# A change to a kernel

A Trainium2 kernel in Tile. Each change is traced through the code before it is run; then its result is given, and at the end why.

## The inputs

From the reference program:

~~~python
D_MODEL = 2048
BATCH = 1
SEQ = 256
DEPTH = 1
RET_HEADS = 8
RET_HEAD_DIM = 256
D_RET = RET_HEADS * RET_HEAD_DIM
CONV_GROUPS = 8
D_CONV = D_MODEL
CONV_WIDTH = 3
D_FF = 5632
CHUNK = 128
ROPE_BASE = 10000.0
EPS = 1e-6
N_BRANCHES = 2
IN_COLS = 4 * D_RET + 3 * D_CONV + N_BRANCHES * D_MODEL
kernel_name = "hybrid_retention_shortconv_convffn_adaln"
_drawn_inputs = setup_inputs
def setup_inputs(seed: int = 0) -> dict:
    key = jax.random.key(seed)
    ks = jax.random.split(key, 20)
    f32 = jnp.float32
    def nrm(k, shape, fan_in):
        return jax.random.normal(k, shape, f32) * (fan_in ** -0.5)
    x = jax.random.normal(ks[0], (BATCH, SEQ, D_MODEL), f32)
    c = jax.random.normal(ks[1], (BATCH, D_MODEL), f32)
    positions = jnp.broadcast_to(jnp.arange(SEQ, dtype=jnp.int32)[None, :], (BATCH, SEQ))
    return {
        "x": x,
        "c": c,
        "positions": positions,
        "norm1_g": 1.0 + 0.02 * jax.random.normal(ks[2], (DEPTH, D_MODEL), f32),
        "norm2_g": 1.0 + 0.02 * jax.random.normal(ks[3], (DEPTH, D_MODEL), f32),
        "w_ada": nrm(ks[4], (DEPTH, D_MODEL, 6 * D_MODEL), D_MODEL),
        "b_ada": 0.02 * jax.random.normal(ks[5], (DEPTH, 6 * D_MODEL), f32),
        "w_in": nrm(ks[6], (DEPTH, D_MODEL, IN_COLS), D_MODEL),
        "b_gate": 0.02 * jax.random.normal(ks[7], (DEPTH, N_BRANCHES * D_MODEL), f32),
        "w_sc": nrm(ks[8], (DEPTH, CONV_WIDTH, D_CONV), CONV_WIDTH),
        "w_ret_o": nrm(ks[9], (DEPTH, D_RET, D_MODEL), D_RET),
        "w_conv_o": nrm(ks[10], (DEPTH, D_CONV, D_MODEL), D_CONV),
        "w_mix_o": nrm(ks[11], (DEPTH, D_MODEL, D_MODEL), D_MODEL),
        "w_up": nrm(ks[12], (DEPTH, D_MODEL, D_FF), D_MODEL),
        "w_gate": nrm(ks[13], (DEPTH, D_MODEL, D_FF), D_MODEL),
        "w_ffconv": nrm(ks[14], (DEPTH, CONV_WIDTH, D_FF), CONV_WIDTH),
        "b_ffconv": 0.02 * jax.random.normal(ks[15], (DEPTH, D_FF), f32),
        "w_down": nrm(ks[16], (DEPTH, D_FF, D_MODEL), D_FF),
        "final_g": 1.0 + 0.02 * jax.random.normal(ks[17], (D_MODEL,), f32),
    }
def setup_inputs(seed=0):
    import zlib
    import numpy as np
    out = dict(_drawn_inputs(seed))
    spreads = {}
    factors = {'norm2_g': 4.788, 'b_gate': 8.0, 'b_ffconv': 8.0, 'final_g': 2.821}
    for name, (base, spread) in spreads.items():
        noise = np.random.default_rng([zlib.crc32(name.encode()), seed]).standard_normal(out[name].shape)
        drawn = base * np.exp(spread * noise) if base else spread * noise
        out[name] = __import__('jax').numpy.asarray(drawn.astype(out[name].dtype))
    for name, factor in factors.items():
        out[name] = (out[name] * factor).astype(out[name].dtype)
    return out
~~~

## The kernel

This version passes the check below.

~~~python
from contextlib import ExitStack
import numpy as np
import concourse.bass as bass
import concourse.tile as tile
from concourse import mybir
from concourse.masks import make_identity
from concourse._compat import with_exitstack
F32 = mybir.dt.float32
F32R = mybir.dt.float32r
I32 = mybir.dt.int32
BF16 = mybir.dt.bfloat16
AF = mybir.ActivationFunctionType
ALU = mybir.AluOpType
P = 128
S = 256
D = 2048
DFF = 5632
H = 8
KT = D // P
CB = 512
UK = 2
EPS = 1e-6
ROPE_BASE = 10000.0
INV_2PI_96 = 0xA2F9836E4E441529FC2757D1 >> 2
LOAD_AHEAD = 9
PREP_AHEAD = 2
IN_PSUM = (0,)
EARLY = "qk"
WHOLE = (1,)
ADA_QK, ADA_RET, ADA_CONV = 16, 21, 36
@with_exitstack
def tile_trunk_block(
    ctx: ExitStack,
    tc: tile.TileContext,
    x, c, positions, norm1_g, norm2_g, w_ada, b_ada, w_in, b_gate, w_sc,
    w_ret_o, w_conv_o, w_mix_o, w_up, w_gate, w_ffconv, b_ffconv, w_down,
    final_g, inv_freq, decay, out,
):
    nc = tc.nc
    x, positions, out = x[0], positions, out[0]
    w_ada, b_ada, w_in, b_gate, w_sc = w_ada[0], b_ada, w_in[0], b_gate[0], w_sc[0]
    w_ret_o, w_conv_o, w_mix_o = w_ret_o[0], w_conv_o[0], w_mix_o[0]
    w_up, w_gate, w_down = w_up[0], w_gate[0], w_down[0]
    w_ffconv, b_ffconv = w_ffconv[0], b_ffconv[0]
    const = ctx.enter_context(tc.tile_pool(name="const", bufs=1))
    big = ctx.enter_context(tc.tile_pool(name="big", bufs=14))
    wpool = ctx.enter_context(tc.tile_pool(name="wpool", bufs=3))
    work = ctx.enter_context(tc.tile_pool(name="work", bufs=5))
    small = ctx.enter_context(tc.tile_pool(name="small", bufs=3))
    ps_acc = ctx.enter_context(tc.tile_pool(name="ps_acc", bufs=6, space=bass.MemoryType.PSUM))
    ps_misc = ctx.enter_context(tc.tile_pool(name="ps_misc", bufs=2, space=bass.MemoryType.PSUM))
    serial = [0]
    def nm(s):
        serial[0] += 1
        return f"{s}_{serial[0]}"
    def acc_bank():
        return ps_acc.tile([P, 512], F32, tag="acc", name=nm("acc"))
    def misc_bank():
        return ps_misc.tile([P, 512], F32, tag="misc", name=nm("misc"))
    def blk8(name, shape, dtype):
        return big.tile(shape, dtype, tag="b8", name=nm(name))
    def w4(name, shape):
        return work.tile(shape, F32, tag="w4", name=nm(name))
    def act_blocks(name, n):
        return [blk8(name, [P, 4, 2, S], F32R) for _ in range(n)]
    def split(src, dst):
        nc.scalar.copy(dst[:, :, 0, :], src)
        nc.vector.tensor_tensor(
            dst[:, :, 1, :], src, dst[:, :, 0, :].bitcast(F32), op=ALU.subtract
        )
    ident = const.tile([P, P], F32, name="ident")
    make_identity(nc, ident)
    ones = const.tile([P, P], F32, name="ones")
    nc.gpsimd.memset(ones, 1.0)
    mhalf = const.tile([P, 8], F32, name="mhalf")
    nc.gpsimd.memset(mhalf, -0.5)
    warm = const.tile([P, 1], F32, name="warm")
    nc.vector.memset(warm, 0.0)
    nc.scalar.activation(warm, warm, AF.Sigmoid)
    x_tok = blk8("x_tok0", [P, D], F32), blk8("x_tok1", [P, D], F32)
    vec0 = w4("vec0", [P, P])
    nc.sync.dma_start(vec0[0:16, :], c[0].rearrange("(r k) -> r k", k=P))
    pos_i = small.tile([P, S], I32, tag="sb", name="pos_i")
    nc.sync.dma_start(pos_i, positions.to_broadcast([P, S]))
    ivf = const.tile([P, 1], F32, name="ivf")
    nc.sync.dma_start(ivf, inv_freq)
    for t in range(2):
        nc.sync.dma_start(x_tok[t], x[t * P:(t + 1) * P, :])
    def turned(vec, n, dst):
        pt = misc_bank()
        nc.tensor.transpose(pt[:, :n], vec[:n, :], ident[:n, :n])
        nc.vector.tensor_copy(dst, pt[:, :n])
        return dst
    c_raw = turned(vec0, 16, const.tile([P, KT], F32, name="c_raw"))
    c_act = const.tile([P, KT], F32, name="c_act")
    nc.scalar.activation(c_act, c_raw, AF.Sigmoid)
    nc.vector.tensor_mul(c_act, c_act, c_raw)
    cos_t = const.tile([P, S], F32, name="cos_t")
    sin_t = const.tile([P, S], F32, name="sin_t")
    def rotary_tables():
        magic = 1.5 * 2.0 ** 23
        parts = [float((INV_2PI_96 >> (84 - 12 * j)) & 0xFFF) * 2.0 ** (-12 * j - 12) for j in range(5)]
        v = nc.vector
        room = blk8("rotary", [P, 8, S], F32)
        ang, a_lo, turn, prod, near = (room[:, i, :] for i in range(5))
        v.tensor_copy(ang, pos_i)
        v.tensor_scalar_mul(ang, ang, ivf[:, 0:1])
        a_hi = small.tile([P, S], F32R, tag="ahi", bufs=1, name="a_hi")
        v.tensor_copy(a_hi, ang)
        v.tensor_sub(a_lo, ang, a_hi.bitcast(F32))
        def fraction(t):
            v.tensor_scalar(near, t, magic, magic, op0=ALU.add, op1=ALU.subtract)
            v.tensor_sub(t, t, near)
        first = True
        for a, whole, n in ((a_hi.bitcast(F32), 3, 5), (a_lo, 2, 4)):
            for j in range(n):
                if j < whole:
                    t = turn if first else prod
                    v.tensor_scalar_mul(t, a, parts[j])
                    fraction(t)
                    if not first:
                        v.tensor_add(turn, turn, prod)
                    first = False
                else:
                    v.scalar_tensor_tensor(turn, a, parts[j], turn, op0=ALU.mult, op1=ALU.add)
        fraction(turn)
        two_pi = 6.283185
        nc.scalar.activation(sin_t, turn, AF.Sin, scale=two_pi)
        v.tensor_scalar_add(turn, turn, 0.25)
        fraction(turn)
        nc.scalar.activation(cos_t, turn, AF.Sin, scale=two_pi)
    rotary_tables()
    def columns(rows, name):
        vec = w4(name, [P, P])
        r0 = 0
        for src in rows:
            v = src.rearrange("(r k) -> r k", k=P)
            nc.gpsimd.dma_start(vec[r0:r0 + v.shape[0], :], v)
            r0 += v.shape[0]
        dst = const.tile([P, r0], F32, name=name + "_t")
        return vec, r0, dst
    NF = DFF // P
    vec1 = columns([norm1_g[0], b_ada[0, 0:2 * D], norm2_g[0], b_ada[0, 3 * D:5 * D]], "vec1")
    vec2 = columns([b_gate, w_sc[0], w_sc[1], w_sc[2]], "vec2")
    vt1, vt2 = turned(*vec1), turned(*vec2)
    vt3 = turned(*columns([w_ffconv[0], w_ffconv[1]], "vec3"))
    vt4 = turned(*columns([w_ffconv[2], b_ffconv], "vec4"))
    n1, bias_sh1, bias_sc1 = vt1[:, 0:16], vt1[:, 16:32], vt1[:, 32:48]
    n2, bias_sh2, bias_sc2 = vt1[:, 48:64], vt1[:, 64:80], vt1[:, 80:96]
    bgate, wsc = vt2[:, 0:32], vt2[:, 32:80]
    wff0, wff1, wff2, bff = vt3[:, 0:NF], vt3[:, NF:2 * NF], vt4[:, 0:NF], vt4[:, NF:2 * NF]
    def rstd_of(parts, n, width, name):
        r = small.tile([P, 8], F32, tag="rstd", name=nm(name))
        nc.vector.tensor_scalar(r[:, :n], parts, 1.0 / width, EPS, op0=ALU.mult, op1=ALU.add)
        nc.gpsimd.tensor_tensor(r[:, :n], r[:, :n], mhalf[:, :n], op=ALU.pow)
        return r
    def sumsq(src, acc_col):
        junk = small.tile([P, 512], BF16, tag="junk", bufs=1, name=nm("junk"))
        n = src.shape[-1]
        nc.scalar.activation(junk[:, :n], src, AF.Square, accum_out=acc_col)
    ss_x = const.tile([P, 2, 4], F32, name="ss_x")
    diag = [w4("diag", [P, P]) for _ in range(2)]
    for t in range(2):
        for q in range(4):
            sumsq(x_tok[t][:, q * 512:(q + 1) * 512], ss_x[:, t, q:q + 1])
        ss_t = small.tile([P, 1], F32, tag="ss2", name=nm("ss_x2"))
        nc.vector.tensor_reduce(ss_t, ss_x[:, t], axis=mybir.AxisListType.X, op=ALU.add)
        r_x = rstd_of(ss_t, 1, D, "r_x")
        nc.vector.tensor_scalar_mul(diag[t], ident, r_x[:, 0:1])
    x_t = [blk8("x_t", [P, 8, S], F32) for _ in range(2)]
    for g in range(8):
        pt = misc_bank()
        for t in range(2):
            for k in range(2):
                kt = 2 * g + k
                nc.tensor.matmul(
                    pt[:, k * S + t * P:k * S + (t + 1) * P],
                    lhsT=x_tok[t][:, kt * P:(kt + 1) * P], rhs=diag[t], start=True, stop=True,
                )
        nc.scalar.copy(x_t[g // 4][:, 2 * (g % 4):2 * (g % 4) + 2, :].rearrange("p k s -> p (k s)"), pt)
    a1 = const.tile([P, KT], F32, name="a1")
    b1 = const.tile([P, KT], F32, name="b1")
    a2 = const.tile([P, KT], F32, name="a2")
    b2 = const.tile([P, KT], F32, name="b2")
    xn1 = act_blocks("xn1", 4)
    units = []
    later = []
    now = [0]
    def after(n, fn):
        later.append([now[0] + n, fn])
    class Call:
        def __init__(self, run=None, load=None):
            self.fn = {"run": run, "load": load}
        def load(self):
            if self.fn["load"]:
                self.fn["load"]()
        def prep(self):
            pass
        def run(self):
            if self.fn["run"]:
                self.fn["run"]()
    class Weights:
        def __init__(self, w, r0, c0, run, whole=False):
            self.w, self.r0, self.c0, self.run_, self.whole = w, r0, c0, run, whole
        def load(self):
            self.raw = wpool.tile([P, UK, CB], F32, tag="raw", bufs=6, name=nm("raw"))
            src = self.w[self.r0:self.r0 + UK * P, self.c0:self.c0 + CB]
            nc.sync.dma_start(self.raw, src.rearrange("(k p) n -> p k n", p=P))
        def prep(self):
            if self.whole:
                return
            self.hi = wpool.tile([P, UK, CB], F32R, tag="hi", name=nm("hi"))
            self.lo = wpool.tile([P, UK, CB], F32R, tag="lo", name=nm("lo"))
            nc.scalar.copy(self.hi, self.raw)
            nc.vector.tensor_tensor(self.lo, self.raw, self.hi.bitcast(F32), op=ALU.subtract)
        def run(self):
            self.run_(self)
    class Ada:
        def __init__(self, k0, nk, c0, c1, width, state, done, bias=False):
            self.k0, self.nk, self.c0, self.c1, self.width = k0, nk, c0, c1, width
            self.state, self.done, self.bias = state, done, bias
        def load(self):
            st, w = self.state, self.width
            if self.k0 == 0:
                st["acc"] = work.tile([P, 2, w], F32, tag="ada", bufs=2, name=nm("ada"))
                if self.bias:
                    nc.gpsimd.memset(st["acc"], 0.0)
                    nc.gpsimd.dma_start(st["acc"][0:1, :, :], self.cols(b_ada))
            self.raw = wpool.tile([P, self.nk, 2, w], F32, tag="raw", bufs=6, name=nm("raw"))
            for k in range(self.nk):
                r0 = (self.k0 + k) * P
                nc.sync.dma_start(self.raw[:, k], self.cols(w_ada[r0:r0 + P, :]))
        def cols(self, w):
            step = self.c1 - self.c0
            v = w[:, self.c0:self.c0 + 2 * step].rearrange("p (s n) -> p s n", s=2)
            return v[:, :, 0:self.width]
        def prep(self):
            acc = self.state["acc"]
            for k in range(self.nk):
                kt = self.k0 + k
                if kt == 0 and not self.bias:
                    nc.vector.tensor_scalar_mul(acc, self.raw[:, k], c_act[:, 0:1])
                    continue
                nc.vector.scalar_tensor_tensor(
                    acc, self.raw[:, k], c_act[:, kt:kt + 1], acc, op0=ALU.mult, op1=ALU.add
                )
            if self.k0 + self.nk == KT:
                self.done(acc)
        def run(self):
            pass
    def columns_of(acc, s0, n):
        ps = misc_bank()
        flat = acc.rearrange("p s n -> p (s n)")
        for i in range(n):
            nc.tensor.matmul(
                ps[:, i:i + 1], lhsT=flat[:, (s0 + i) * P:(s0 + i + 1) * P], rhs=ones[:, 0:1],
                start=True, stop=True,
            )
        return ps
    def shift_of(ps, b, bias, k0, n):
        nc.vector.tensor_tensor(b[:, k0:k0 + n], ps, bias[:, k0:k0 + n], op=ALU.add)
    def scale_of(ps, a, bias, norm, k0, n):
        sl = slice(k0, k0 + n)
        nc.vector.tensor_tensor(a[:, sl], ps, bias[:, sl], op=ALU.add)
        nc.vector.scalar_tensor_tensor(
            a[:, sl], a[:, sl], 1.0, norm[:, sl], op0=ALU.add, op1=ALU.mult)
    def products(ps, u, xt, k0, t, first, end):
        for k in range(UK):
            xk = xt(k0 + k)
            xh = xk[:, 0, t * P:(t + 1) * P]
            xl = xk[:, 1, t * P:(t + 1) * P]
            nc.tensor.matmul(ps, lhsT=xh, rhs=u.hi[:, k, :], start=k0 + k == first, stop=False)
            nc.tensor.matmul(ps, lhsT=xh, rhs=u.lo[:, k, :], start=False, stop=False)
            nc.tensor.matmul(ps, lhsT=xl, rhs=u.hi[:, k, :], start=False, stop=k0 + k == end - 1)
    def x_block(w, r0, c0, xt, nk, epilogue):
        st = {}
        def run_at(k0):
            def run(u):
                if k0 == 0:
                    st["ps"] = [acc_bank() for _ in range(2)]
                for t in range(2):
                    products(st["ps"][t], u, xt, k0, t, 0, nk)
                    if k0 + UK == nk:
                        epilogue(t, st["ps"][t])
            return run
        return [Weights(w, r0 + k0 * P, c0, run_at(k0)) for k0 in range(0, nk, UK)]
    def w_block(w, c0, xt, epilogue):
        st = {}
        def run_at(k0):
            def run(u):
                if k0 == 0:
                    st["ps"] = [acc_bank() for _ in range(4)]
                for i in range(4):
                    ps = st["ps"][i]
                    for k in range(UK):
                        xk = xt(k0 + k)
                        first, last = k0 + k == 0, k0 + k == KT - 1
                        nc.tensor.matmul(
                            ps, lhsT=u.hi[:, k, i * P:(i + 1) * P],
                            rhs=xk.rearrange("p h s -> p (h s)"), start=first, stop=False,
                        )
                        nc.tensor.matmul(
                            ps[:, 0:S], lhsT=u.lo[:, k, i * P:(i + 1) * P],
                            rhs=xk[:, 0, :], start=False, stop=last,
                        )
                    if last:
                        b = small.tile([P, S], F32, tag="sb", name=nm("sb"))
                        nc.scalar.copy(b, ps[:, S:2 * S])
                        epilogue(i, ps[:, 0:S], b)
            return run
        return [Weights(w, k0 * P, c0, run_at(k0)) for k0 in range(0, KT, UK)]
    def at(blocks):
        return lambda kt: blocks[kt // 4][:, kt % 4]
    xn1_at = at(xn1)
    chunks = [(0, 2), (2, 6), (6, 10), (10, 14), (14, 16)]
    def xn1_ready(k0, k1):
        def done(acc):
            n = k1 - k0
            ps = columns_of(acc, 0, 2 * n)
            shift_of(ps[:, 0:n], b1, bias_sh1, k0, n)
            scale_of(ps[:, n:2 * n], a1, bias_sc1, n1, k0, n)
            for k in range(k0, k1, 2):
                xk = x_t[k // 8][:, k % 8:k % 8 + 2, :]
                for i in range(2):
                    kt = k + i
                    nc.scalar.activation(
                        xk[:, i, :], xk[:, i, :], AF.Identity,
                        scale=a1[:, kt:kt + 1], bias=b1[:, kt:kt + 1],
                    )
                split(xk, xn1[k // 4][:, k % 4:k % 4 + 2])
        return done
    v_tok = [blk8("v_tok", [P, D], F32) for _ in range(2)]
    sg_tok = [blk8("sg_tok", [P, D], F32) for _ in range(2)]
    def in_block(col, e):
        return w_block(w_in, col, xn1_at, e)
    def whole_products(ps, u, k0, t, first, end):
        for k in range(k0, k0 + UK):
            nc.tensor.matmul(
                ps, lhsT=x_t[k // 8][:, k % 8, t * P:(t + 1) * P], rhs=u.raw[:, k - k0, :],
                start=k == first, stop=k == end - 1,
            )
    def start_block(j, in_psum, whole):
        dst = [(v_tok, sg_tok)[j // 4][t][:, (j % 4) * CB:(j % 4 + 1) * CB] for t in range(2)]
        st = {}
        def finish(t, ps, n):
            d = dst[t]
            if n == 0 and not in_psum:
                nc.scalar.copy(d, ps)
                return
            if not in_psum:
                nc.vector.tensor_tensor(d, ps, d, op=ALU.add)
            if n < len(chunks) - 1:
                return
            if j < 4:
                if in_psum:
                    nc.scalar.copy(d, ps)
            elif in_psum:
                nc.scalar.activation(d, ps, AF.Sigmoid)
                nc.vector.tensor_tensor(d, d, ps, op=ALU.mult)
            else:
                sig = work.tile([P, CB], F32, tag="xtmp", bufs=2, name=nm("sig"))
                nc.scalar.activation(sig, d, AF.Sigmoid)
                nc.vector.tensor_tensor(d, d, sig, op=ALU.mult)
        def run_at(n, k0):
            def run(u):
                c0, c1 = (0, KT) if in_psum else chunks[n]
                if k0 == c0:
                    st["ps"] = [acc_bank() for _ in range(2)]
                for t in range(2):
                    ps = st["ps"][t]
                    if whole:
                        whole_products(ps, u, k0, t, c0, c1)
                    else:
                        products(ps, u, xn1_at, k0, t, c0, c1)
                    if k0 + UK == chunks[n][1] and (not in_psum or k0 + UK == KT):
                        finish(t, ps, n)
            return run
        col = (2 + j // 4) * D + (j % 4) * CB
        return [[Weights(w_in, k0 * P, col, run_at(n, k0), whole) for k0 in range(*ch, UK)]
                for n, ch in enumerate(chunks)]
    def start_turned(col, done):
        st = {}
        def run_at(n, k0):
            def run(u):
                c0, c1 = chunks[n]
                if k0 == c0:
                    st["ps"] = [acc_bank() for _ in range(2)]
                if k0 == 0:
                    st["sum"] = w4("sum", [P, 4, S])
                for i in range(4):
                    ps = st["ps"][i // 2][:, (i % 2) * S:(i % 2 + 1) * S]
                    for k in range(UK):
                        xk = xn1_at(k0 + k)
                        wh, wl = (w[:, k, i * P:(i + 1) * P] for w in (u.hi, u.lo))
                        first = k0 + k == c0 and i % 2 == 0
                        last = k0 + k == c1 - 1 and i % 2 == 1
                        nc.tensor.matmul(ps, lhsT=wh, rhs=xk[:, 0, :], start=first, stop=False)
                        nc.tensor.matmul(ps, lhsT=wh, rhs=xk[:, 1, :], start=False, stop=False)
                        nc.tensor.matmul(ps, lhsT=wl, rhs=xk[:, 0, :], start=False, stop=last)
                    if k0 + UK == c1 and i % 2:
                        d = st["sum"][:, i - 1:i + 1, :].rearrange("p k s -> p (k s)")
                        if n == 0:
                            nc.scalar.copy(d, st["ps"][i // 2])
                        else:
                            nc.vector.tensor_tensor(d, st["ps"][i // 2], d, op=ALU.add)
                if k0 + UK == KT:
                    done(st["sum"])
            return run
        return [[Weights(w_in, k0 * P, col, run_at(n, k0)) for k0 in range(*ch, UK)]
                for n, ch in enumerate(chunks)]
    blocks = [start_block(j, j in IN_PSUM, j in WHOLE) for j in range(8)]
    ret0 = {}
    for key in EARLY:
        col = 0 if key == "q" else D
        blocks.append(start_turned(col, (lambda key: lambda x: rotate(x, ret0, key))(key)))
    def spread(seq, extra, tail=0):
        got, n, put = [], len(seq) - tail, 0
        for i, u in enumerate(seq):
            got.append(u)
            want = min(len(extra), -(-(i + 1) * len(extra) // n))
            got += extra[put:want]
            put = want
        return got
    seq = []
    for n, (k0, k1) in enumerate(chunks):
        st = {}
        width, c0 = (k1 - k0) * P, k0 * P
        nk = CB // width
        ada = [Ada(kt, nk, c0, D + c0, width, st, xn1_ready(k0, k1)) for kt in range(0, KT, nk)]
        units += spread(seq, ada, 2) if seq else ada
        seq = [u for b in blocks for u in b[n]]
    units += seq
    g1b = {}
    g2b = {}
    def bcast_done(store, half, name):
        def done(acc):
            if "t" not in store:
                store["t"] = blk8(name, [P, D], F32)
            for s in range(2):
                ps = misc_bank()
                nc.tensor.matmul(ps, lhsT=ones, rhs=acc[:, s, :], start=True, stop=True)
                c0 = (2 * half + s) * CB
                nc.scalar.copy(store["t"][:, c0:c0 + CB], ps)
        return done
    def vec_done(which, half):
        def done(acc):
            ps = columns_of(acc, 0, 8)
            if which == "shift":
                shift_of(ps[:, 0:8], b2, bias_sh2, 8 * half, 8)
            else:
                scale_of(ps[:, 0:8], a2, bias_sc2, n2, 8 * half, 8)
        return done
    def ada_units(m, half, done, bias=False):
        st = {}
        c0 = m * D + half * 2 * CB
        return [Ada(kt, 1, c0, c0 + CB, CB, st, done, bias) for kt in range(KT)]
    ada_mid = []
    for half in range(2):
        ada_mid += ada_units(3, half, vec_done("shift", half))
        ada_mid += ada_units(4, half, vec_done("scale", half))
    for half in range(2):
        ada_mid += ada_units(2, half, bcast_done(g1b, half, "g1b"), True)
    ada_ff = []
    for half in range(2):
        ada_ff += ada_units(5, half, bcast_done(g2b, half, "g2b"), True)
    def take(extra, n):
        got = extra[:n]
        del extra[:n]
        return got
    dec = {}
    y_t = []
    def wide(t, n):
        return t[:, None, :].to_broadcast([P, n, S])
    def rotate(xx, store, key):
        t1 = w4("rot", [P, 4, S])
        o = w4("rotated", [P, 4, S])
        nc.vector.tensor_tensor(t1, xx, wide(cos_t, 4), op=ALU.mult)
        nc.vector.tensor_tensor(xx, xx, wide(sin_t, 4), op=ALU.mult)
        nc.vector.tensor_tensor(o[:, 0::2, :], t1[:, 0::2, :], xx[:, 1::2, :], op=ALU.subtract)
        nc.vector.tensor_tensor(o[:, 1::2, :], t1[:, 1::2, :], xx[:, 0::2, :], op=ALU.add)
        store[key] = o
        if key == "k":
            after(2, store["next"])
    def rot_block(col, store, key):
        xs = {}
        def e(i, a, b):
            if i == 0:
                xs["x"] = w4("qk", [P, 4, S])
            nc.vector.tensor_tensor(xs["x"][:, i, :], a, b, op=ALU.add)
            if i == 3:
                rotate(xs["x"], store, key)
        return in_block(col, e)
    def retention(pair, st):
        def scores():
            st["pt"] = []
            for h2 in range(2):
                qh, kh = st["q"][:, 2 * h2:2 * h2 + 2, :], st["k"][:, 2 * h2:2 * h2 + 2, :]
                ps = misc_bank()
                for d in range(2):
                    nc.tensor.matmul(ps[:, 0:S], lhsT=kh[:, d, 0:P], rhs=qh[:, d, :],
                                     start=d == 0, stop=d == 1)
                for d in range(2):
                    nc.tensor.matmul(ps[:, S:S + P], lhsT=kh[:, d, P:S], rhs=qh[:, d, P:S],
                                     start=d == 0, stop=d == 1)
                pt = small.tile([P, S + P], F32, tag="pt", bufs=2, name=nm("pt"))
                hd = 2 * pair + h2
                nc.vector.tensor_tensor(pt[:, 0:S], ps[:, 0:S], dec["t"][:, hd, :], op=ALU.mult)
                nc.vector.tensor_tensor(pt[:, S:S + P], ps[:, S:S + P], dec["t"][:, hd, 0:P], op=ALU.mult)
                st["pt"].append(pt)
            after(2, mix)
        def mix():
            ss = small.tile([P, 4], F32, tag="ss", name=nm("ss"))
            yp = []
            for h2 in range(2):
                pt, hd = st["pt"][h2], 2 * pair + h2
                cols = slice(hd * S, (hd + 1) * S)
                ps = misc_bank()
                nc.tensor.matmul(ps[:, 0:S], lhsT=pt[:, 0:P], rhs=v_tok[0][:, cols], start=True, stop=True)
                nc.tensor.matmul(ps[:, S:2 * S], lhsT=pt[:, P:S], rhs=v_tok[0][:, cols], start=True, stop=False)
                nc.tensor.matmul(ps[:, S:2 * S], lhsT=pt[:, S:S + P], rhs=v_tok[1][:, cols], start=False, stop=True)
                for t in range(2):
                    sumsq(ps[:, t * S:(t + 1) * S], ss[:, 2 * h2 + t:2 * h2 + t + 1])
                yp.append(ps)
            r = rstd_of(ss, 4, S, "r_y")
            y = w4("y_tok", [P, 2, 2, S])
            for h2 in range(2):
                hd = 2 * pair + h2
                for t in range(2):
                    nc.vector.scalar_tensor_tensor(
                        y[:, t, h2, :], yp[h2][:, t * S:(t + 1) * S],
                        r[:, 2 * h2 + t:2 * h2 + t + 1],
                        sg_tok[t][:, hd * S:(hd + 1) * S], op0=ALU.mult, op1=ALU.mult,
                    )
            st["y"] = y
            after(3, turn)
        def turn():
            yb = blk8("y_t", [P, 4, 2, S], F32R)
            y_t.append(yb)
            y = st["y"]
            for g in range(2):
                ps = misc_bank()
                for k in range(2):
                    for t in range(2):
                        nc.tensor.transpose(
                            ps[:, k * S + t * P:k * S + (t + 1) * P],
                            y[:, t, g, k * P:(k + 1) * P], ident,
                        )
                split(ps.rearrange("p (k s) -> p k s", k=2), yb[:, 2 * g:2 * g + 2])
        st["next"] = scores
        return st
    def load_decay():
        dec["t"] = blk8("decay", [P, H, S], F32)
        tc.keep_in_program_order(nc.scalar.dma_start(dec["t"], decay))
    units.insert(len(units) - 8, Call(load_decay))
    seq = []
    for pair in range(4):
        st = retention(pair, ret0 if pair == 0 else {})
        if pair > 0 or "q" not in EARLY:
            seq += rot_block(pair * CB, st, "q")
        if pair > 0 or "k" not in EARLY:
            seq += rot_block(D + pair * CB, st, "k")
    units += spread(seq, take(ada_mid, ADA_QK))
    def gate_block(col, store, key):
        def e(i, a, b):
            if i == 0:
                store[key] = w4("gate", [P, 4, S])
            nc.vector.tensor_tensor(b, a, b, op=ALU.add)
            t = (col - 7 * D) // P + i
            nc.scalar.activation(store[key][:, i, :], b, AF.Sigmoid, bias=bgate[:, t:t + 1])
        return in_block(col, e)
    mixp = {}
    def ret_block(j, store):
        def e(i, a, b):
            if j % 2 == 0 and i == 0:
                mixp[j // 2] = blk8("mixp", [P, 8, S], F32)
            nc.vector.tensor_tensor(b, a, b, op=ALU.add)
            nc.vector.tensor_tensor(
                mixp[j // 2][:, (4 * j + i) % 8, :], b, store["g"][:, i, :], op=ALU.mult
            )
        return w_block(w_ret_o, j * CB, lambda kt: y_t[kt // 4][:, kt % 4], e)
    seq = []
    for j in range(4):
        st = {}
        seq += gate_block(7 * D + j * CB, st, "g")
        seq += ret_block(j, st)
    units += spread(seq, take(ada_mid, ADA_RET))
    conv_t = []
    def conv_blocks(j):
        st = {}
        def e_c(i, a, b):
            if i == 0:
                st["c"] = w4("cg", [P, 4, S])
            nc.vector.tensor_tensor(st["c"][:, i, :], a, b, op=ALU.add)
        def e_x(i, a, b):
            if i == 0:
                st["u"] = w4("u", [P, 4, S + 2])
                nc.gpsimd.memset(st["u"][:, :, 0:2], 0.0)
                st["y"] = w4("conv", [P, 4, S])
            nc.vector.tensor_tensor(b, a, b, op=ALU.add)
            u, y = st["u"][:, i, :], st["y"][:, i, :]
            nc.vector.tensor_tensor(u[:, 2:S + 2], st["c"][:, i, :], b, op=ALU.mult)
            t = 4 * j + i
            nc.scalar.mul(y, u[:, 2:S + 2], wsc[:, 32 + t:33 + t])
            nc.vector.scalar_tensor_tensor(
                y, u[:, 1:S + 1], wsc[:, 16 + t:17 + t], y, op0=ALU.mult, op1=ALU.add)
            nc.vector.scalar_tensor_tensor(
                y, u[:, 0:S], wsc[:, t:t + 1], y, op0=ALU.mult, op1=ALU.add)
        def e_b(i, a, b):
            nc.vector.tensor_tensor(b, a, b, op=ALU.add)
            y = st["y"][:, i, :]
            nc.vector.tensor_tensor(y, y, b, op=ALU.mult)
            if i == 3:
                yb = blk8("conv_t", [P, 4, 2, S], F32R)
                conv_t.append(yb)
                split(st["y"], yb)
        return (in_block(5 * D + j * CB, e_c) + in_block(6 * D + j * CB, e_x)
                + in_block(4 * D + j * CB, e_b))
    seq = []
    for j in range(4):
        seq += conv_blocks(j)
    units += spread(seq, take(ada_mid, ADA_CONV))
    mixed = []
    def conv_o_block(j, store):
        def e(i, a, b):
            nc.vector.tensor_tensor(b, a, b, op=ALU.add)
            g = store["g"][:, i, :]
            nc.vector.tensor_tensor(g, g, b, op=ALU.mult)
            nc.vector.tensor_tensor(g, g, mixp[j // 2][:, (4 * j + i) % 8, :], op=ALU.add)
            if i == 3:
                mb = blk8("mixed", [P, 4, 2, S], F32R)
                mixed.append(mb)
                split(store["g"], mb)
        return w_block(w_conv_o, j * CB, lambda kt: conv_t[kt // 4][:, kt % 4], e)
    seq = []
    for j in range(4):
        st = {}
        seq += gate_block(8 * D + j * CB, st, "g")
        seq += conv_o_block(j, st)
    units += spread(seq, ada_mid, 2)
    h_tok = {}
    ss_h = const.tile([P, 2, 4], F32, name="ss_h")
    def reload_x():
        for t in range(2):
            h_tok[t] = blk8("h_tok", [P, D], F32)
            nc.scalar.dma_start(h_tok[t], x[t * P:(t + 1) * P, :])
    def residual(j, t, ps, gate):
        cols = slice(j * CB, (j + 1) * CB)
        tmp = work.tile([P, CB], F32, tag="xtmp", bufs=2, name=nm("res"))
        nc.vector.tensor_tensor(tmp, ps, gate["t"][:, cols], op=ALU.mult)
        nc.vector.tensor_tensor(h_tok[t][:, cols], h_tok[t][:, cols], tmp, op=ALU.add)
    def mix_epilogue(j):
        def e(t, ps):
            residual(j, t, ps, g1b)
            sumsq(h_tok[t][:, j * CB:(j + 1) * CB], ss_h[:, t, j:j + 1])
        return e
    units.append(Call(reload_x))
    for j in range(4):
        units += x_block(w_mix_o, 0, j * CB, lambda kt: mixed[kt // 4][:, kt % 4], KT, mix_epilogue(j))
    xn2 = []
    def norm2():
        ss = small.tile([P, 2], F32, tag="ss2", name="ss_h2")
        nc.vector.tensor_reduce(ss, ss_h, axis=mybir.AxisListType.X, op=ALU.add)
        r = rstd_of(ss, 2, D, "r_h")
        for f in range(4):
            hn = w4("hn", [P, 2, CB])
            for t in range(2):
                nc.vector.tensor_scalar_mul(
                    hn[:, t, :], h_tok[t][:, f * CB:(f + 1) * CB], r[:, t:t + 1])
            xb = blk8("xn2", [P, 4, 2, S], F32R)
            xn2.append(xb)
            for g in range(2):
                ps = misc_bank()
                tmp = work.tile([P, 2, S], F32, tag="xtmp", bufs=2, name=nm("xtmp"))
                for k in range(2):
                    for t in range(2):
                        nc.tensor.transpose(
                            ps[:, k * S + t * P:k * S + (t + 1) * P],
                            hn[:, t, (2 * g + k) * P:(2 * g + k + 1) * P], ident,
                        )
                    kt = 4 * f + 2 * g + k
                    nc.vector.tensor_scalar(
                        tmp[:, k, :], ps[:, k * S:(k + 1) * S], a2[:, kt:kt + 1],
                        b2[:, kt:kt + 1], op0=ALU.mult, op1=ALU.add,
                    )
                split(tmp, xb[:, 2 * g:2 * g + 2])
    units.append(Call(norm2))
    ff_t = {}
    def ff_blocks(j):
        st = {}
        def e_g(i, a, b):
            if i == 0:
                st["g"] = w4("ffg", [P, 4, S + 2])
                nc.gpsimd.memset(st["g"][:, :, 0:2], 0.0)
                st["y"] = w4("ffy", [P, 4, S])
            g, y, t = st["g"][:, i, :], st["y"][:, i, :], 4 * j + i
            nc.vector.tensor_tensor(g[:, 2:S + 2], a, b, op=ALU.add)
            nc.scalar.activation(y, g[:, 2:S + 2], AF.Identity, scale=wff2[:, t:t + 1], bias=bff[:, t:t + 1])
            nc.vector.scalar_tensor_tensor(
                y, g[:, 1:S + 1], wff1[:, t:t + 1], y, op0=ALU.mult, op1=ALU.add)
            nc.vector.scalar_tensor_tensor(
                y, g[:, 0:S], wff0[:, t:t + 1], y, op0=ALU.mult, op1=ALU.add)
            if i == 3:
                sg = w4("ffs", [P, 4, S])
                nc.scalar.activation(sg, st["y"], AF.Sigmoid)
                nc.vector.tensor_tensor(st["y"], st["y"], sg, op=ALU.mult)
        def e_u(i, a, b):
            nc.vector.tensor_tensor(b, a, b, op=ALU.add)
            y = st["y"][:, i, :]
            nc.vector.tensor_tensor(y, y, b, op=ALU.mult)
            if i == 3:
                fb = blk8("ff_t", [P, 4, 2, S], F32R)
                ff_t[j] = fb
                split(st["y"], fb)
        xt = lambda kt: xn2[kt // 4][:, kt % 4]
        return w_block(w_gate, j * CB, xt, e_g) + w_block(w_up, j * CB, xt, e_u)
    ss_o = const.tile([P, 2, 4], F32, name="ss_o")
    fgb = {}
    def load_final():
        fgb["t"] = blk8("fgb", [P, D], F32)
        nc.scalar.dma_start(fgb["t"], final_g[None, :].to_broadcast([P, D]))
    def down_epilogue(j, final):
        def e(t, ps):
            residual(j, t, ps, g2b)
            if final:
                cols = slice(j * CB, (j + 1) * CB)
                sumsq(h_tok[t][:, cols], ss_o[:, t, j:j + 1])
                nc.vector.tensor_tensor(
                    h_tok[t][:, cols], h_tok[t][:, cols], fgb["t"][:, cols], op=ALU.mult)
        return e
    NB = DFF // CB
    cut = 6
    for b0, b1_, final in ((0, cut, False), (cut, NB, True)):
        seq = []
        for j in range(b0, b1_):
            seq += ff_blocks(j)
        units += seq if final else spread(seq, ada_ff)
        if final:
            units.append(Call(load_final))
        for j in range(4):
            units += x_block(
                w_down, b0 * CB, j * CB,
                (lambda b: lambda kt: ff_t[b + kt // 4][:, kt % 4])(b0),
                4 * (b1_ - b0), down_epilogue(j, final),
            )
    n = len(units)
    for i in range(-LOAD_AHEAD, n):
        if i + LOAD_AHEAD < n:
            units[i + LOAD_AHEAD].load()
        if i + PREP_AHEAD < n and i + PREP_AHEAD >= 0:
            units[i + PREP_AHEAD].prep()
        if i < 0:
            continue
        now[0] = i
        units[i].run()
        due = [f for when, f in later if when <= i]
        later[:] = [z for z in later if z[0] > i]
        for f in due:
            f()
    ss = small.tile([P, 2], F32, tag="ss2", name="ss_o2")
    nc.vector.tensor_reduce(ss, ss_o, axis=mybir.AxisListType.X, op=ALU.add)
    r = rstd_of(ss, 2, D, "r_o")
    for q in range(2):
        for t in range(2):
            cols = slice(q * 1024, (q + 1) * 1024)
            if q:
                nc.scalar.mul(h_tok[t][:, cols], h_tok[t][:, cols], r[:, t:t + 1])
            else:
                nc.vector.tensor_scalar_mul(h_tok[t][:, cols], h_tok[t][:, cols], r[:, t:t + 1])
            nc.sync.dma_start(out[t * P:(t + 1) * P, cols], h_tok[t][:, cols])
_INS = ['x', 'c', 'positions', 'norm1_g', 'norm2_g', 'w_ada', 'b_ada', 'w_in', 'b_gate', 'w_sc',
        'w_ret_o', 'w_conv_o', 'w_mix_o', 'w_up', 'w_gate', 'w_ffconv', 'b_ffconv', 'w_down', 'final_g']
def _constants():
    half = P
    inv = (ROPE_BASE ** (-np.arange(half, dtype=np.float64) / half)).astype(np.float32)
    gamma = 1.0 - 2.0 ** (-5.0 - np.arange(H, dtype=np.float64))
    diff = np.arange(S)[None, :] - np.arange(P)[:, None]
    dec = np.where(diff[:, None, :] >= 0,
                   gamma[None, :, None] ** np.maximum(diff, 0)[:, None, :], 0.0) / 16.0
    return {"inv_freq": inv[:, None].copy(), "decay": dec.astype(np.float32)}
def kernel(**inputs):
    import concourse.bacc as bacc
    from concourse.bass_utils import run_bass_kernel_spmd
    nc = bacc.Bacc("TRN2", target_bir_lowering=False, num_devices=1)
    arrays, args = {}, []
    given = {name: np.ascontiguousarray(inputs[name]) for name in _INS}
    given.update(_constants())
    for name, a in given.items():
        arrays[f"in_{name}"] = a
        args.append(nc.dram_tensor(f"in_{name}", a.shape, mybir.dt.from_np(a.dtype), kind="ExternalInput").ap())
    args.append(nc.dram_tensor("out", (1, S, D), F32, kind="ExternalOutput").ap())
    with tile.TileContext(nc) as tc:
        tile_trunk_block(tc, *args)
    r = run_bass_kernel_spmd(nc, [arrays], core_ids=[0])
    return r.results[0]["out"]
~~~

## The check

Each version is built for the chip and then run in the instruction-level simulator with its race detector on. The run must end, and the outputs must be finite and agree with the reference within bounds. A version can fail by a data race, a semaphore race, a deadlock, NaN or inf, wrong values, a read of memory that it has not written, or a refusal by the build. The simulator fills memory that was never written with NaN and refuses most reads of bytes that still belong to an earlier tile. Tile gives a tile its slot at its first write; tiles of one tag take their slots in the order in which the code first writes them, while other ready work may be reordered; a deadlock over slots is found when the kernel is built.

## Change 1, to the kernel above

~~~diff
--- before.py
+++ after.py
@@ -89,7 +89,7 @@
     def turned(vec, n, dst):
         pt = misc_bank()
         nc.tensor.transpose(pt[:, :n], vec[:n, :], ident[:n, :n])
-        nc.vector.tensor_copy(dst, pt[:, :n])
+        tc.keep_in_program_order(nc.vector.tensor_copy(dst, pt[:, :n]))
         return dst
     c_raw = turned(vec0, 16, const.tile([P, KT], F32, name="c_raw"))
     c_act = const.tile([P, KT], F32, name="c_act")
@@ -103,7 +103,7 @@
         v = nc.vector
         room = blk8("rotary", [P, 8, S], F32)
         ang, a_lo, turn, prod, near = (room[:, i, :] for i in range(5))
-        v.tensor_copy(ang, pos_i)
+        tc.keep_in_program_order(v.tensor_copy(ang, pos_i))
         v.tensor_scalar_mul(ang, ang, ivf[:, 0:1])
         a_hi = small.tile([P, S], F32R, tag="ahi", bufs=1, name="a_hi")
         v.tensor_copy(a_hi, ang)
@@ -130,8 +130,9 @@
         fraction(turn)
         nc.scalar.activation(cos_t, turn, AF.Sin, scale=two_pi)
     rotary_tables()
+    vecs = w4("vecs", [P, 4, P])
     def columns(rows, name):
-        vec = w4(name, [P, P])
+        vec = vecs[:, int(name[3]) - 1, :]
         r0 = 0
         for src in rows:
             v = src.rearrange("(r k) -> r k", k=P)
@@ -142,9 +143,12 @@
     NF = DFF // P
     vec1 = columns([norm1_g[0], b_ada[0, 0:2 * D], norm2_g[0], b_ada[0, 3 * D:5 * D]], "vec1")
     vec2 = columns([b_gate, w_sc[0], w_sc[1], w_sc[2]], "vec2")
-    vt1, vt2 = turned(*vec1), turned(*vec2)
-    vt3 = turned(*columns([w_ffconv[0], w_ffconv[1]], "vec3"))
-    vt4 = turned(*columns([w_ffconv[2], b_ffconv], "vec4"))
+    vec3 = columns([w_ffconv[0], w_ffconv[1]], "vec3")
+    vec4 = columns([w_ffconv[2], b_ffconv], "vec4")
+    vt1, vt2, vt3, vt4 = (vec[2] for vec in (vec1, vec2, vec3, vec4))
+    def turn_vectors():
+        for vec in (vec1, vec2, vec3, vec4):
+            turned(*vec)
     n1, bias_sh1, bias_sc1 = vt1[:, 0:16], vt1[:, 16:32], vt1[:, 32:48]
     n2, bias_sh2, bias_sc2 = vt1[:, 48:64], vt1[:, 64:80], vt1[:, 80:96]
     bgate, wsc = vt2[:, 0:32], vt2[:, 32:80]
@@ -157,12 +161,13 @@
     def sumsq(src, acc_col):
         junk = small.tile([P, 512], BF16, tag="junk", bufs=1, name=nm("junk"))
         n = src.shape[-1]
-        nc.scalar.activation(junk[:, :n], src, AF.Square, accum_out=acc_col)
+        return nc.scalar.activation(junk[:, :n], src, AF.Square, accum_out=acc_col)
     ss_x = const.tile([P, 2, 4], F32, name="ss_x")
-    diag = [w4("diag", [P, P]) for _ in range(2)]
+    diags = w4("diags", [P, 2, P])
+    diag = [diags[:, t, :] for t in range(2)]
     for t in range(2):
         for q in range(4):
-            sumsq(x_tok[t][:, q * 512:(q + 1) * 512], ss_x[:, t, q:q + 1])
+            tc.keep_in_program_order(sumsq(x_tok[t][:, q * 512:(q + 1) * 512], ss_x[:, t, q:q + 1]))
         ss_t = small.tile([P, 1], F32, tag="ss2", name=nm("ss_x2"))
         nc.vector.tensor_reduce(ss_t, ss_x[:, t], axis=mybir.AxisListType.X, op=ALU.add)
         r_x = rstd_of(ss_t, 1, D, "r_x")
@@ -430,6 +435,7 @@
         units += spread(seq, ada, 2) if seq else ada
         seq = [u for b in blocks for u in b[n]]
     units += seq
+    units.insert(4, Call(turn_vectors))
     g1b = {}
     g2b = {}
     def bcast_done(store, half, name):
~~~

### Trace

1. The hunks in order.
 - `turned`: its PSUM-to-SBUF copy is wrapped in `tc.keep_in_program_order`. It touches tag `misc` (2 banks) and each `dst`.
 - `rotary_tables`: the copy of `pos_i` into `ang` is wrapped the same way.
 - `columns`: four `[P, P]` tiles become slices of one `vecs` `[P, 4, P]`, tag `w4` (5 slots).
 - `vec1` to `vec4`: all four loads are traced early. The transposes move into `turn_vectors`, and `vt1` to `vt4` are taken as `vec[2]`.
 - `sumsq`: it returns its instruction.
 - `diag`: two tiles become slices of `diags` `[P, 2, P]`, tag `w4`. The eight x-side `sumsq` calls are wrapped.
 - `units.insert(4, Call(turn_vectors))`: one unit is added to the list.

2. Indices and shapes of `vecs`. `int(name[3]) - 1` gives 0, 1, 2, 3 for "vec1" to "vec4". The row counts are 16+32+16+32 = 96 for vec1, 32+16+16+16 = 80 for vec2, 44+44 = 88 for vec3 and 88 for vec4, all within 128. Each DMA writes `vec[r0:r0 + v.shape[0], :]`, and the transpose reads `vec[:n, :]` with n = r0. Rows 96 to 127 of slice 0, and the like in the others, stay unwritten. Does anything read them? The only reader is `vec[:n, :]`, so no NaN enters. The slice starts at partition 0 and has unit step along the row, a legal stationary or moving operand for the tensor engine. The output `pt[:, :n]` is 128 by n in one bank, and the copy reads exactly those columns.

3. Are `vt1` to `vt4` written before they are read? They are now written only when `turn_vectors` runs, while views such as `bias_sh1 = vt1[:, 16:32]` are made earlier. Taking a view writes and reads nothing. The first reads are in `xn1_ready`, through `shift_of` and `scale_of`.
 For chunk 0, `(0, 2)`, the width is 256 and nk = 512 / 256 = 2, so there are 8 `Ada` units, kt = 0, 2, ..., 14. At that point `seq` is empty, so they open `units` at indices 0 to 7. After the insertion they are at 0 to 3 and 5 to 8, and the call is at 4.
 `done` fires in the prep of the last `Ada`, where `self.k0 + self.nk == KT`. That is index 8, prepped at i = 6 because `PREP_AHEAD` is 2. `turn_vectors` runs at i = 4. The writes are therefore traced two trips before the first reads, and Tile's RAW tracking orders them.
 Had the call run at i = 6 it would have come after the prep of that trip; at 4 it does not. The other readers (`n2`, `bias_sh2`, `bias_sc2`, `bgate`, `wsc`, `wff*`, `bff`) are traced much later.

4. Does the insertion disturb other positions? `units.insert(4, ...)` comes after `units += seq`, when all start units are in place. The decay insertion uses `len(units) - 8`, counted from the end, so it keeps its place. `after` works with `now[0] + n`, also relative. `Call` has `load`, `prep` and `run`, so the loop's three calls are legal.

5. Slots of tag `w4`. The first writes now run `vec0`, `vecs`, `diags`, then `sum` for q and `sum` for k: five tiles for five slots. The sixth, `rot`, waits for `vec0`, which is free after the c transpose. `vecs` is free after i = 4 and `diags` after the x_t matmuls. None of these releases depends on `sum`. The tag already holds `[P, 4, S + 2]`, 4128 bytes a partition. `vecs` needs 2048 and `diags` 1024, so the pool does not grow.

6. Slots of tag `misc`. The order was c, vec1 to vec4, then the eight x_t groups. Now it is c, the eight groups, vec1 to vec4, then `columns_of`. Each of the four banks is released by its own copy. The x_t banks are released by `nc.scalar.copy`, which needs matmuls on `diag`. Does any x_t bank need a vector turned later? `diag` comes from `ident`, `ss_x` and `mhalf`, none of them from `vt1` to `vt4`. No cycle closes through the two banks.

7. The kept order on the vector queue. What the wrapper does is not printed, so the test is whether program order on the issuing engine can hold. For the copies at i = 4, the earlier vector work includes `Ada` preps up to index 6. Their raw tiles are number 0 to 5 of tag `raw`, since index 4 has no tile; six slots hold them without reuse.
 Loads run further ahead. At i = 4 unit 13 is loaded, raw tile 12, which needs tile 6 (unit 7) freed by its prep at i = 5, after the copies. Could that be a circle? The load is on `nc.sync` and the copy on `nc.vector`, so an order within the vector queue does not tie them. A wrapper ordering all engines would tie them, but the passing code wraps the decay DMA at a place where loads likewise run nine units ahead over six slots; such a wrapper would already have stopped there. That concern closes.

8. The copies' own inputs. They wait for PE transposes of `vecs`, which wait for gpsimd-queue DMAs from DRAM. Those DMAs are traced before `rstd_of` and depend on no later vector result. The `ang` copy waits for `pos_i`, a sync DMA traced before it.

9. The kept `sumsq` calls on scalar. Earlier scalar work is the sigmoid of `c_raw` and the two `Sin` activations, fed by the rotary vector chain. That chain needs `pos_i` and `ivf` and nothing from `ss_x`. `junk` has one slot, and each write is its own tile's last access, so the next one can follow. The other callers ignore the new return value. Whether the builder's activation with `accum_out` hands back what the wrapper takes is not printed.

10. `diags`. `tensor_scalar_mul(diag[t], ident, r_x[:, 0:1])` writes all 128 by 128 of slice t before the matmuls with `rhs=diag[t]`, and Tile orders the two. Both slices are in SBUF and fp32, legal for both engines. The Trainium skill (PSUM) says a `first_mm` clears bits and not data, so the four x_t products of one bank, each `start=True, stop=True` on disjoint columns, keep their values. The same holds for the transposes, each in its own bank.

11. Weighing. No fault was found. The riskiest new access is the read of `bias_sh1`, `bias_sc1` and `n1` in `xn1_ready`; it is closed by `units.insert(4, Call(turn_vectors))`, which runs at i = 4 against the prep of index 8 at i = 6. The remaining risk is a slot or order cycle from the kept instructions, for which the traced dependences all point backwards. The forecast is a pass.

Verdict before the run: it passes the check (chance of passing: 88 in 100).

### Result

The version passed the check.

## Why change 1 passed

A near version deadlocked:

~~~text
DeadlockException: Deadlock detected!
Tile diag_11_165 (needed by I-193, InstTensorScalarPtr from kernel.py::172) is waiting for a slot of tag 'w4' of pool 'work' (bufs=5); all of that tag's slots are held by diag_10_164, vec1_6_143, vec2_7_149, vec3_8_155, vec4_9_159.
Tile misc_28_208 (needed by I-209, InstMatmult from kernel.py::179) is waiting for a slot of tag 'misc' of pool 'ps_misc' (bufs=2); all of that tag's slots are held by misc_26_196, misc_27_202.
Tile hi_91_438 (needed by I-440, InstTensorCopy from kernel.py::217) is waiting for a slot of tag 'hi' of pool 'wpool' (bufs=3); all of that tag's slots are held by hi_65_340, hi_77_382, hi_84_410.
[cut]
~~~

From that version to this one:

~~~diff
--- before.py
+++ after.py
@@ -131,6 +131,7 @@
         nc.scalar.activation(cos_t, turn, AF.Sin, scale=two_pi)
     rotary_tables()
+    vecs = w4("vecs", [P, 4, P])
     def columns(rows, name):
-        vec = w4(name, [P, P])
+        vec = vecs[:, int(name[3]) - 1, :]
         r0 = 0
         for src in rows:
@@ -163,5 +164,6 @@
         return nc.scalar.activation(junk[:, :n], src, AF.Square, accum_out=acc_col)
     ss_x = const.tile([P, 2, 4], F32, name="ss_x")
-    diag = [w4("diag", [P, P]) for _ in range(2)]
+    diags = w4("diags", [P, 2, P])
+    diag = [diags[:, t, :] for t in range(2)]
     for t in range(2):
         for q in range(4):
~~~

Moving the vector transposes into `turn_vectors` lengthens the lives of the staging rows: their `misc` banks now come after those of the eight x_t groups. In the near version `vec = w4(name, [P, P])` took one slot per vector. The message lists vec1, vec2, vec3, vec4 and diag_10 in all five `w4` slots, with diag_11 waiting.

The x_t matmuls with t = 1 read `diag[1]`, so misc_26 and misc_27 could not finish and misc_28 waited for a bank. The code then closes the cycle: the transposes that would free vec1 to vec4 take `misc` banks only after the x_t groups, and those groups need diag_11. The `hi` wait is likely downstream.

In this version `vecs = w4("vecs", [P, 4, P])` holds all four vectors in one slot and `diags = w4("diags", [P, 2, P])` holds both diagonals in another. Even with `vec0` still live that is three of five, so neither diagonal waits for `turn_vectors`.

The deciding rule comes from the check's text and the message: tiles of one tag get slots in the order of their first writes, and tiles whose release needs a later waiter close a cycle when they hold all of that tag's slots. Only these lines differ between the two versions.

On a chip. No chip run of this version is shown, and a pass in the simulator leaves that open.

The trace in hindsight. The forecast was right. Step 5 decided it: its order `vec0`, `vecs`, `diags`, `sum`, `sum` recounts to five tiles for five slots, so the diagonals never wait. Step 6 asked only whether x_t needs turned values, not whether the diagonals need slots that unturned vectors hold; that link is the real danger, and step 11 ranked a read order as riskiest instead.

Step 9 is incomplete: "Earlier scalar work is the sigmoid of `c_raw` and the two `Sin` activations" leaves out `nc.scalar.activation(warm, warm, AF.Sigmoid)`; there are four such activations. The conclusion stands.

Steps 7 and 9 rested on unprinted wrapper behaviour. The pass settles that the build accepts these wrapped calls and finds no cycle.

To carry over. When transposes that free staging tiles are moved behind other work, count the slots of the staging tag that stay held until then, and check whether that work needs a slot of the same tag.
